# A change to a kernel

A Trainium2 kernel in raw Bass. Each change is traced through the code before it is run; then its result is given, and at the end why.

## The inputs

From the reference program:

~~~python
D_MODEL = 1024
BATCH = 1
SEQ = 256
DEPTH = 2
N_META = 16
BLK = 128
PAD = BLK - N_META
ROPE_THETA = 10000.0
EPS = 1e-6
NEG = -1e30
FOX_HEADS = 8
FOX_DH = 64
MLA_HEADS = 8
MLA_NOPE = 64
MLA_ROPE = 32
MLA_V = 64
MLA_QLORA = 384
MLA_KVLORA = 256
SWA_HEADS = 8
SWA_KV_HEADS = 2
SWA_DH = 64
WINDOW = 128
BRANCH_W = 512
N_BRANCH = 3
SPLIT_SIZES = (
    FOX_HEADS * FOX_DH, FOX_HEADS * FOX_DH, FOX_HEADS * FOX_DH, FOX_HEADS, BRANCH_W,
    MLA_QLORA, MLA_KVLORA, MLA_ROPE, BRANCH_W,
    SWA_HEADS * SWA_DH, SWA_KV_HEADS * SWA_DH, SWA_KV_HEADS * SWA_DH, BRANCH_W,
    N_BRANCH * D_MODEL,
)
N_IN = sum(SPLIT_SIZES)
MIX_W = D_MODEL // 4
N_BRANCH_2 = 4
CHUNK = 64
ROPE_BASE = 10000.0
CONV_K = 4
RET_HEADS = 4
RET_DK = MIX_W // RET_HEADS
RET_DV = MIX_W // RET_HEADS
SSD_HEADS = 4
SSD_P = MIX_W // SSD_HEADS
SSD_N = 128
SSD_GROUPS = 2
SSD_CONV_CH = MIX_W + 2 * SSD_GROUPS * SSD_N
GLA_HEADS = 4
GLA_DK = MIX_W // (2 * GLA_HEADS)
GLA_DV = MIX_W // GLA_HEADS
def setup_inputs(seed=0):
    out = dict(first_inputs(seed))
    for name, value in second_inputs(seed + 1).items():
        if name != "x":
            out[name + "_2"] = value
    return out
def setup_inputs(seed=0):
    import zlib
    import numpy as np
    out = dict(_drawn_inputs(seed))
    spreads = {}
    factors = {'norm_g': 3.106,
     'g_cq': 8.0,
     'g_ckv': 6.299,
     'sinks': 5.607,
     'ret_norm_g_2': 20.437,
     'ssd_conv_b_2': 3.099,
     'ssd_norm_g_2': 11.948,
     'gla_b_alpha_2': 3.5,
     'gla_norm_g_2': 21.0,
     'ml_conv_b_2': 7.532,
     'ml_b_i_2': 64.0,
     'ml_norm_g_2': 22.315,
     'final_norm_g_2': 7.742,
     'ffn_norm_g_2': 6.651}
    for name, (base, spread) in spreads.items():
        noise = np.random.default_rng([zlib.crc32(name.encode()), seed]).standard_normal(out[name].shape)
        drawn = base * np.exp(spread * noise) if base else spread * noise
        out[name] = jnp.asarray(drawn.astype(out[name].dtype))
    for name, factor in factors.items():
        out[name] = (out[name] * factor).astype(out[name].dtype)
    return out
~~~

## The kernel

This version passes the check below. Parts that the changes do not touch are left out, as marked.

~~~python
from contextlib import ExitStack
import numpy as np
import concourse.bass as bass
from concourse import mybir
F32 = mybir.dt.float32
F32R = mybir.dt.float32r
U32 = mybir.dt.uint32
ALU = mybir.AluOpType
ACT = mybir.ActivationFunctionType
AX = mybir.AxisListType
P = 128
D = 1024
KT = D // P
DEPTH = 2
META = 16
SEQ = 256
TA = META + SEQ
EPS = 1e-6
NEG = -1e30
THETA = 10000.0
SLOT = 2080
NSLOT = 4
NHIGH = 2
# ... lines 24 to 28 left out
EXPERTS = 8
# ... lines 30 to 35 left out
HALF = NF // 2
UPS = EXPERTS * HALF
TILES = 3 * UPS
def constants():
    f = np.float32
    cols, parts = {}, []
    def put(name, a):
        full = np.zeros((P, a.shape[1]), f)
        full[:a.shape[0]] = a
        at = sum(x.shape[1] for x in parts)
        cols[name] = (at, a.shape[1])
# ... lines 47 to 91 left out
def build(nc, a, consts, out, events):
    ccols, _, c_shared, c_first = constants()
    with ExitStack() as ctx:
        new = {}
        limit = nc.sbuf_bytes_remaining // 4 - 16
        n_low = (NSLOT + NHIGH) * SLOT + 2 * KT * TA
# ... lines 98 to 104 stand in the diff
            with nc.sbuf_tensor("memr_ring", [P, at_tail - at_ring], F32R) as memr_ring:
                pass
            with nc.sbuf_tensor("below_tail", [P, at_tail - at_ring], F32):
# ... lines 108 to 119 left out
        def carve(*shape):
            n = int(np.prod(shape))
            top[0] += n
            first = top[0] - n
            assert top[0] <= limit and (first >= n_low or top[0] <= n_low), (first, n, limit)
            if first < n_low:
                return shaped(mem_low[:, first:top[0]], shape)
            return shaped(mem_high[:, first - n_low:top[0] - n_low], shape)
        def carve_both(*shape):
            v = carve(*shape)
            lo = top[0] - int(np.prod(shape))
            if lo < n_low:
                return v, shaped(memr[:, lo:top[0]], shape)
            if lo >= at_tail:
                return shaped(mem_tail[:, lo - at_tail:top[0] - at_tail], shape), \
                    shaped(memr_tail[:, lo - at_tail:top[0] - at_tail], shape)
            return v, shaped(memr_ring[:, lo - at_ring:top[0] - at_ring], shape)
# ... lines 137 to 143 left out
        h, hl = carve_both(KT, TA)
        at_hh = top[0]
        hf, hh = high_places(KT, TA)
        assert top[0] == n_low
        x = carve(KT, TA)
# ... lines 149 to 155 stand in the diff
        asc = carve(4, TA)
        stat = carve(2, 16)
        mark = top[0] = -(-top[0] // 8) * 8
        def const(name, parts=P):
            at, n = ccols[name]
            if at < c_shared:
                return cs[0:parts, at:at + n]
            if at < c_first:
                return cs1[0:parts, at - c_shared:at - c_shared + n]
# ... lines 165 to 177 stand in the diff
        ptm = [carve(W2B) for _ in range(2)]
        ptx = [carve(TA) for _ in range(2)]
        assert top[0] <= at_sq + KT * TA
        late = asc.rearrange("p a b -> p (a b)")
# ... lines 182 to 226 left out
        raw, raw_r = map(list, zip(*[carve_both(2048) for _ in range(6)]))
# ... lines 228 to 258 left out
        banks = [ctx.enter_context(nc.psum_tensor(f"bank{i}", [P, 512], F32)) for i in range(8)]
        ACC = banks[0:2]
        SB = banks[2:4]
        TB = banks[4:6]
        XB = banks[6]
        OB = banks[7]
# ... lines 265 to 271 left out
        def sig(name, *key, by=1):
            s = family(name)
            counts[name] += by
            new[(name, *key)] = counts[name]
            value_of[0] = s, counts[name]
            return s, by
        def at(name, *key):
            return family(name), events.get((name, *key), 1)
# ... lines 280 to 286 left out
        tiles = []
# ... lines 288 to 292 left out
        def full(eng, *name):
            n = unit[name]
            eng.wait_ge(*at(f"acc_full{n % 2}", *name))
            return ACC[n % 2]
        def free(*name):
            n = unit[name]
            s = family(f"acc_free{n % 2}")
            value_of[0] = s, n // 2 + 1
            return s, 1
        def evacuated(*name):
            n = unit[name]
            return family(f"acc_free{n % 2}"), n // 2 + 1
        class Steps:
            def __init__(self, eng, own):
                self.eng, self.own, self.last = eng, own, None
            def __call__(self, ins, signal=None):
                s, by = signal or sig(self.own)
                ins.then_inc(s, by)
                self.last = value_of[0]
            def settle(self):
                if self.last:
                    self.eng.wait_ge(*self.last)
# ... lines 315 to 318 left out
        def pc(name, i=0, parts=P, at_=0):
            c, par_ = (pcol1[name][0] + i, par1) if name in pcol1 else (pcol2[name][0] + i, par2)
            return par_[at_:at_ + parts, c:c + 1]
# ... lines 322 to 345 left out
        n1, par1, pcol1 = len(param_dmas), par, pcol
        par, pcol = par2, pcol2
        vecs(layers("mix_g"), a["mix_norm_g_2"], 8)
        for nm in ("ret", "ssd", "gla", "ml"):
# ... lines 350 to 450 left out
        def mlp(pe, l):
# ... lines 452 to 462 left out
            for c, (f0, nf) in enumerate(STEPS):
                for f in range(nf):
                    F = f0 + f
# ... lines 466 to 471 left out
                    for m, k, i in order:
                        _, _, _, high, low = up_parts(F, m)
# ... lines 474 to 485 left out
        def transposes(pe, g):
# ... lines 487 to 493 left out
            for qt, (q0, nq) in enumerate(TT):
                if not q0 and c:
                    continue
                for kt in range(qt + 1):
                    k0, nk = TT[kt]
                    dst = (XB[0:nk, q0:q0 + nq], TB[g % 2][0:nk, q0 - META:q0 - META + nq],
# ... lines 500 to 519 left out
        def first_row(l):
            return META if l == DEPTH - 1 else 0
# ... lines 522 to 527 left out
        def down_tile(d):
            return 3 * d + 6 if d < UPS - 2 else TILES - UPS + d
# ... lines 530 to 659 left out
        def moe_act(act):
            A, cp = nc.scalar.activation, nc.scalar.copy
            for t in range(2):
                for c in range(2):
                    act.wait_ge(*at("htok_full", t, c))
                    cp(htok_h[:, t, 512 * c:512 * c + 512], YB[2 * t + c][:, :]).then_inc(*sig("htok_high", t, c))
            act.wait_ge(*at("top_diff"))
            A(route[:, 7, 0:2], route[:, 6, 0:2], ACT.Exp).then_inc(*sig("top_exp"))
            def high(p, n):
                act.wait_ge(family(f"m_raw{n % RAW}"), p * (16 * TILES // RAW) + 16 * (n // RAW + 1))
                act.wait_ge(*tile_done(p, n - HI))
                cp(hi_r[n % HI], raw[n % RAW]).then_inc(family("m_high"), 1)
# ... lines 672 to 675 left out
            def picked_out(p, e):
                for j in range(2):
                    act.wait_ge(family("m_picked"), p * 2 * EXPERTS + 2 * e + j + 1)
                    cp(picked[0:CAP, 512 * j:512 * j + 512], (XB, OB)[j][0:CAP, :]).then_inc(family("m_picked_out"), 1)
# ... lines 680 to 684 left out
            def y_high(p, e):
                act.wait_ge(*tile_done(p, down_tile(HALF * e + HALF - 1)))
                for j in range(2):
                    cp(ye_h[0:CAP, 512 * j:512 * j + 512], SB[j][0:CAP, :]).then_inc(family("m_y_high"), 1)
            def body(p):
                for s in range(UPS + 2):
# ... lines 691 to 693 left out
                    if s < UPS:
                        high(p, up_tile(s, 0))
                        if s == 0:
# ... lines 697 to 702 stand in the diff
                            .then_inc(family("m_tanh"), 1)
                    if c == 0 and e:
                        act.wait_ge(family("m_gt_full"), p * EXPERTS + e)
                        cp(gt_r[0:CAP, :], XB[0:CAP, 0:T]).then_inc(family("m_gt"), 1)
                    if c == 9 and e + 1 < EXPERTS:
                        picked_out(p, e + 1)
                    if c == 10 and e + 1 < EXPERTS:
                        expert_in(p, e + 1)
# ... lines 711 to 717 stand in the diff
            V = nc.vector
            S3, TS, TTn = V.scalar_tensor_tensor, V.tensor_scalar, V.tensor_tensor
# ... lines 720 to 747 left out
            for t in range(2):
                for c in range(2):
                    part = slice(512 * c, 512 * c + 512)
# ... lines 751 to 767 left out
            st(V.tensor_reduce(route[:, 15, 0:1], b[:, 0:8], AX.X, ALU.max), free("total"))
# ... lines 769 to 774 left out
            def low(p, n):
                dve.wait_ge(family("m_high"), p * TILES + n + 1)
                TTn(raw_r[n % RAW], raw[n % RAW], hi_f[n % HI], ALU.subtract).then_inc(family("m_split"), 1)
            def he_low(p, e, j):
# ... lines 779 to 781 left out
                TTn(he_l[e % 2][:, 4 * j:4 * j + 4, :], (XB, OB)[j][:, 0:4 * CAP].rearrange("p (k c) -> p k c", k=4),
                    he_f[e % 2][:, 4 * j:4 * j + 4, :], ALU.subtract).then_inc(family("m_he"), 1)
# ... lines 784 to 789 left out
            def y_low(p, e):
                for j in range(2):
                    part = slice(512 * j, 512 * j + 512)
                    dve.wait_ge(family("m_y_high"), p * 2 * EXPERTS + 2 * e + j + 1)
                    TTn(ye_l[0:CAP, part], SB[j][0:CAP, :], ye_f[0:CAP, part], ALU.subtract).then_inc(family("m_y_low"), 1)
            def add(p, e, r):
                dve.wait_ge(family("m_scattered"), p * 4 * EXPERTS + 4 * e + r + 1)
                v = x2[:, 2 * r:2 * r + 2, :]
                TTn(v, (XB, OB)[r % 2][:, :].rearrange("p (j c) -> p j c", j=2), v, ALU.add).then_inc(family("m_added"), 1)
            def body(p):
                place(p, 0)
                for s in range(UPS + 2):
# ... lines 802 to 804 left out
                    if s < UPS:
                        low(p, up_tile(s, 0))
                        if s == 0:
# ... lines 808 to 813 stand in the diff
                        S3(out=hid[2 + g % 2][0:CAP, 0:T], in0=hid[g % 2][0:CAP, 0:T], scalar=1.0,
                           in1=ACC[g % 2][0:CAP, 0:T], op0=ALU.add, op1=ALU.mult).then_inc(family("m_silu"), 1)
                        dve.wait_ge(family("m_silu"), p * UPS + g + 1)
                        S3(out=act_e[0:CAP, g % 2, :], in0=hid[2 + g % 2][0:CAP, 0:T],
                           scalar=slot_gate[0:CAP, g // HALF % 2:g // HALF % 2 + 1], in1=ACC[g % 2][0:CAP, T:2 * T], op0=ALU.mult, op1=ALU.mult).then_inc(family("m_hidden"), 1)
                    if s >= 2:
# ... lines 820 to 826 stand in the diff
                        place(p, e + 1)
                    if c == 10 and e + 1 < EXPERTS:
# ... lines 829 to 841 left out
        def _(pe):
            def open_group(name):
                n = unit[name] = len(unit)
                if n >= 2:
                    old = next(k for k, v in unit.items() if v == n - 2)
                    pe.wait_ge(*evacuated(*old))
                return ACC[n % 2]
            def gemm(name, mms, out, chunk=None):
                bank = open_group(name)
                key = fresh.pop() if fresh else None
                for i, (lhsT, rhs) in enumerate(mms):
                    if key is not None:
                        pe.wait_ge(*at("h_ready", key, i))
                    ins = pe.matmul(out(bank), lhsT, rhs, start=(i == 0), stop=(i == len(mms) - 1))
                ins.then_inc(*sig(f"acc_full{unit[name] % 2}", *name))
                if chunk is not None:
                    last_use[chunk] = (f"acc_full{unit[name] % 2}", *name)
# ... lines 859 to 863 left out
            def split_chunk(w, l, lo, hi):
                c = hi - lo
                return split_pieces(w[l][:, lo:hi], KT, c, (0, P, c) if c > P + 16 else (0, c))
            def split_pieces(src, kt, c, cuts):
# ... lines 868 to 871 left out
                high, low = hring_r[(len(splits) - 1) % NHIGH], wring_r[n % NSLOT]
                return n, first, *(v[:, 0:kt * c].rearrange("p (k c) -> p k c", k=kt) for v in (high, low))
            seen = [-1]
            def gemm3(name, ch, c0, m, operands, out, slots=tuple(range(KT)), key=None, src=(hh, hl)):
                n, first, high, low = ch
# ... lines 877 to 880 left out
                bank = open_group(name)
                key = fresh.pop() if fresh else key
                kinds = ((high, src[0], "h_high"), (high, src[1], "h_ready"), (low, src[0], None))
# ... lines 884 to 895 left out
                last_use[n] = event
                for i in range(first, tile + 1):
# ... lines 898 to 912 stand in the diff
                                w_, h_, event = kinds[i]
                                if event and name is names[0]:
                                    pe.wait_ge(*at(event, key, k))
                                ins = pe.matmul(bank[0:m, lo:n], w_[:, k, c0:c0 + m], h_[:, k, lo:n],
                                                start=(k == 0 and i == 0), stop=(k == KT - 1 and i == 2))
                        if part == (2,):
                            ins.then_inc(*sig(f"acc_full{unit[name] % 2}", *name))
                events_ = [(f"acc_full{unit[name] % 2}", *name) for name in names]
                last_use[ch[0]] = events_[1]
                for i in range(first, tile + 1):
                    if tiles[i][2] > cols[0]:
# ... lines 924 to 929 stand in the diff
                                start=(k == 0), stop=(k == KT - 1))
                if k == KT - 1:
                    ins.then_inc(*sig("sum_full", bank is OB, key))
            def feat3(name, ch, c0, m, n, lo=0, **kw):
                gemm3(name, ch, c0, m, lambda w_, h_: (w_, h_[:, lo:n]), lambda b: b[0:m, lo:n], **kw)
# ... lines 935 to 938 left out
            pe.wait_ge(*at("tables"))
            pe.wait_ge(*at("x_loaded", 2))
            xs = gates.rearrange("p a b -> p (a b)")
            for j in range(KT):
                bank = open_group(("xt", j))
# ... lines 944 to 946 left out
                ins.then_inc(*sig(f"acc_full{j % 2}", "xt", j))
            def rope2(name):
                pe.wait_ge(*evacuated(*name))
                gemm(("rot", *name), [(const("rot64"), asc[:, rope_no[name] % 2, 0:T])], lambda b: b[:, 0:T])
            def sum_squares(name, key, n, weights=None):
                bank = open_group(name)
                for k in range(KT):
                    pe.wait_ge(*at("squares", key, k))
# ... lines 955 to 957 left out
                fresh.append(key)
            def mix_sum(k):
# ... lines 960 to 978 stand in the diff
                        feat3(("z", l, 0), ch, 8, P, TA, lo=m0)
                for c in range(2):
                    ch = split_chunk(win, l, 1024 + 256 * c, 1280 + 256 * c)
                    for t, (t0, nt) in enumerate(TT):
                        tok3(("fv", l, t, c), ch, 0, 256, t0, nt)
                ch = split_chunk(win, l, 1672, 1928)
                for j in range(2):
# ... lines 986 to 996 stand in the diff
                    feat3(("z", l, 4 + j), ch, j % 2 * P, P, TA, lo=m0)
                    if j == 1:
                        if l == 0:
                            pe.wait_ge(*at("tables1"))
# ... lines 1001 to 1008 stand in the diff
                for j in range(4):
                    if j % 2 == 0:
                        ch = split_chunk(win, l, 3240 + j * P, 3240 + (j + 2) * P)
                    feat3(("wq", l, j), ch, j % 2 * P, P, TA, lo=m0)
# ... lines 1013 to 1025 left out
                for j in range(2):
                    feat3(("mr", l, j), ch, j * P, P, TA, lo=m0, slots=(0, 1, 2), key=None if j else ("low_rank", l, 0),
                          src=low_rank[1:])
# ... lines 1029 to 1034 left out
                for j in range(4):
                    feat3(("mk", l, j), ch, j * P, P, TA, slots=(3, 4), key=None if j else ("low_rank", l, 3),
                          src=low_rank[1:])
# ... lines 1038 to 1074 left out
                for j in range(KT):
                    if j % 2 == 0:
                        ch = split_chunk(a["w_out"], l, j * P, (j + 2) * P)
                    feat3(("wo", l, j), ch, j % 2 * P, P, TA, lo=m0, slots=[merged_slot(k) for k in range(KT)],
                          key=None if j else ("merged", l))
                    if l == DEPTH - 1:
                        if j == 0:
# ... lines 1082 to 1092 stand in the diff
                for t in range(2):
                    tok3((*name, t), ch, c0, m, t * P, P)
            def norm2(key):
                sum_squares(("ss2", key), key, T)
            win = a["w_in_2"]
            for l in range(DEPTH):
# ... lines 1099 to 1152 left out
                bank = open_group(("rt", l))
# ... lines 1154 to 1157 left out
                for t in range(2):
                    bank = open_group(("sxt", l, t))
# ... lines 1160 to 1208 left out
            for t in range(2):
                for c in range(2):
                    bank = open_group(("yt", t, c))
# ... lines 1212 to 1215 left out
        def _(sp):
            def ring_chunk(n):
                if n >= NSLOT:
                    sp.wait_ge(*at(*last_use[n - NSLOT]))
                for o, k, c, src in chunks[n]:
                    sp.dma_start(wring[n % NSLOT][:, o:o + k * c].rearrange("p (k c) -> p k c", k=k), src)\
                        .then_inc(*sig(f"w_loaded{n % NSLOT}", n, by=16))
            def mlp_step(c):
                f0, nf = STEPS[c]
                if c >= 3:
                    sp.wait_ge(*at("mlp_down", c - 3))
                lo, hi = f0 * P, (f0 + nf) * P
                for m, w in enumerate((a["ffn_w1_2"], a["ffn_w3_2"])):
                    sp.dma_start(mring[c % 3][:, 2048 * m:2048 * m + KT * nf * P].rearrange("p (k c) -> p k c", k=KT),
                                 w[0][:, lo:hi].rearrange("(k p) c -> p k c", p=P)).then_inc(*sig(f"mlp_w13_{c % 3}", c, by=16))
                sp.dma_start(mring[c % 3][:, 4096:4096 + nf * D].rearrange("p (k c) -> p k c", k=nf),
# ... lines 1232 to 1245 stand in the diff
                ring_chunk(n)
                if n >= params2_from[0]:
                    for dst, src in later[:6]:
                        sp.dma_start(dst, src, allow_slow_non_contiguous=True)\
                            .then_inc(*sig("mix_gains" if len(later) == len(param_dmas) - n1 else "params2", by=16))
                        later = later[1:]
            assert not later
            sp.wait_ge(*at("mix_done", 0))
# ... lines 1254 to 1257 left out
            sp.wait_ge(*at("up1", NF - 1))
# ... lines 1259 to 1261 left out
            for t in range(2):
                for c in range(2):
                    sp.wait_ge(*evacuated("yt", t, c))
                    sp.dma_start(out[0, t * P:(t + 1) * P, 512 * c:512 * c + 512], ytok[:, t, 512 * c:512 * c + 512])\
                        .then_inc(*sig("out_stored", by=16))
            sp.wait_ge(*at("out_stored"))
        @block.gpsimd
        def _(pool):
            pl = Steps(pool, "pool_own")
            pl(pool.memset(eps[:, 0:1], EPS))
# ... lines 1272 to 1277 stand in the diff
            for l in range(DEPTH):
                pool.wait_ge(*at("c_ready", l))
                for hd in range(HEADS):
                    pool.dma_start(kf[64:65, hd, :], tsc[hd:hd + 1, 3, :]).then_inc(*sig("c_moved", l, by=16))
# ... lines 1282 to 1285 left out
            pool.wait_ge(*at("pt_act", 24 * DEPTH - 1))
            pool.wait_ge(*at("o_full", 12 * DEPTH - 1))
            pool.dma_start(cs2, consts[:, c_first:c_all]).then_inc(*sig("tables2", by=16))
# ... lines 1289 to 1292 left out
            pool.wait_ge(*at("merged", DEPTH - 1, KT - 1))
# ... lines 1294 to 1297 left out
            for v in (agla, xbc[:, :, 0:3], mqk[:, :, 0:3], rows):
                pl(pool.memset(v, 0.0), sig("memory_set2", 1) if v is rows else None)
                pl.settle()
        @block.scalar
        def _(act):
# ... lines 1303 to 1309 stand in the diff
                s_, _, _ = tiles[i]
                if s_ < NHIGH:
# ... lines 1312 to 1314 left out
            def high_parts(until, done=None):
                while high_no[0] < until and (done is None or freed_by(high_no[0]) <= done):
# ... lines 1317 to 1324 left out
                    raw, high = (v[:, 0:kt * c].rearrange("p (k c) -> p k c", k=kt)[:, :, c0:c1]
                                 for v in (wring[n % NSLOT], hring_r[s_ % NHIGH]))
                    cp(high, raw).then_inc(*sig("w_high", i))
            def ahead(*name):
                cast_before[name] = high_no[0]
                if name in tile_of:
                    tile = tile_of[name]
                    high_parts(min(tile + 1 + AHEAD, min(e for e in phase_end[2:] if e > tile)), tile)
            def follow(*name):
                full(act, *name)
                cast_before[name] = high_no[0]
                if tile_use[tile_of[name]][1:] == name:
                    ahead(*name)
            def high_tile(key, k, src, slot, n, lo=0):
                st.settle()
                cp(hh[:, slot, lo:n], src[:, lo:n]).then_inc(*sig("h_high", key, k))
            def high_h(key, n):
                for k in range(KT):
                    act.wait_ge(*at("h_raw", key, k))
                    cp(hh[:, k, 0:n], h[:, k, 0:n]).then_inc(*sig("h_high", key, k))
            act.wait_ge(*at("memory_set"))
            def squares(key, src, n, ready, group=None, lo=0, then=None):
                for k in range(KT):
                    if group:
                        follow(*group(k))
                    act.wait_ge(*ready(k))
                    if k == 0:
                        st(A(stat[0:1, 1, 14:15], eps[0:1, 0:1], ACT.Sqrt))
# ... lines 1353 to 1358 stand in the diff
                   sig("root_done", slot, key))
            def root(name, slot, dim, n=TA, least=0, lo=0):
# ... lines 1361 to 1373 stand in the diff
                    ahead("z", l, j)
                for nm, dst, lo in (("fq", qf, m0), ("fk", kf, 0)):
                    for j in range(4):
                        b = full(act, nm, l, j)
# ... lines 1378 to 1383 left out
                    if nm == "fq":
                        act.wait_ge(*evacuated("ff", l))
# ... lines 1386 to 1389 left out
                for c in range(2):
                    for t, (t0, nt) in enumerate(TT):
                        b = full(act, "fv", l, t, c)
                        st(cp(vf[0:nt, t, 256 * c:256 * c + 256], b[0:nt, 0:256]), free("fv", l, t, c))
# ... lines 1394 to 1412 stand in the diff
                    name = "low_rank", l, i // 3 * 3
                    act.wait_ge(*at("h_raw", name, i % 3))
                    st(cp(low_rank[1][:, i, :], cqkv[:, i, :]), sig("h_high", name, i % 3))
# ... lines 1416 to 1509 left out
            for l in range(DEPTH):
# ... lines 1511 to 1593 left out
                def up_high(F, m):
# ... lines 1595 to 1601 left out
                    c, raw, _, high, _ = up_parts(F, m)
# ... lines 1603 to 1622 left out
                if l == 0:
# ... lines 1624 to 1626 left out
                    for F in range(NF):
# ... lines 1628 to 1630 left out
                        else:
                            act.wait_ge(*at("h_ready", ("ffn", l), KT - 1))
# ... lines 1633 to 1639 left out
            for t in range(2):
                for c in range(2):
                    b = full(act, "yt", t, c)
                    cp(ytok[:, t, 512 * c:512 * c + 512], b[:, :]).then_inc(*free("yt", t, c))
        @block.vector
        def _(dve):
# ... lines 1646 to 1662 stand in the diff
                st(V.reciprocal(rstd[:, slot, d0 + lo:n], rstd[:, slot, d0 + lo:n]))
                st.settle()
                for i, k in enumerate(tiles):
                    st(V.scalar_tensor_tensor(out=dst[:, k, lo:n - d0], in0=src[:, k, d0 + lo:n], scalar=pc(gcol, i),
                                              in1=rstd[:, slot, d0 + lo:n], op0=ALU.mult, op1=ALU.mult),
                       done(i) if done else None)
                if then:
                    for k in tiles:
                        then(k)
            def low_tile(key, k, src, slot, n, lo=0):
                dve.wait_ge(*at("h_high", key, k))
                st(V.tensor_tensor(hl[:, slot, lo:n], src[:, lo:n], hf[:, slot, lo:n], ALU.subtract), sig("h_ready", key, k))
            def low_h(key, k, n):
                dve.wait_ge(*at("h_high", key, k))
                st(V.tensor_tensor(hl[:, k, 0:n], h[:, k, 0:n], hf[:, k, 0:n], ALU.subtract), sig("h_ready", key, k))
            low_no = [0]
            def low_until(until):
                while low_no[0] < until:
# ... lines 1681 to 1685 left out
                    raw, high, low = (v[:, 0:kt * c].rearrange("p (k c) -> p k c", k=kt)[:, :, c0:c1]
                                      for v in (wring[n % NSLOT], hring[s_ % NHIGH], wring_r[n % NSLOT]))
                    st(V.tensor_tensor(low, raw, high, ALU.subtract), sig("w_split", i))
            def low_after(*name):
                low_until(cast_before.get(name, 0))
            def ready(*name):
                low_until(tile_of.get(name, -1) + 1)
                return full(dve, *name)
            def low_up(F, m):
                dve.wait_ge(*at("up_high", F, m))
                _, raw, high, _, low = up_parts(F, m)
                st(V.tensor_tensor(low, raw, high, ALU.subtract), sig("up_split", F, m))
            def silu_tile(l, j):
                b = ready("z", l, j)
                dve.wait_ge(*at("z_tanh", l, j))
                lo = first_row(l)
                st(V.scalar_tensor_tensor(out=zs[:, j, lo:], in0=zs[:, j, lo:], scalar=1.0, in1=b[:, lo:TA],
# ... lines 1703 to 1712 stand in the diff
                st.settle()
                if l:
# ... lines 1715 to 1725 left out
                st(V.tensor_tensor_scan(tsc[0:8, 2, :], const("ones", 8)[:, 0:1].broadcast_to((8, TA)),
                                        tsc[0:8, 3, :], 0.0, ALU.mult, ALU.add))
                for c in range(2):
                    low_after("fv", l, 2, c)
                st.settle()
# ... lines 1731 to 1738 stand in the diff
                    b = ready(*name)
                    st.settle()
                    st(V.tensor_tensor(tsc[0:m, 0, c0:], mat_src[:, c0:], cos[:, c0:], ALU.mult))
# ... lines 1742 to 1755 left out
                for i in range(5):
                    name = "low_rank", l, i // 3 * 3
                    dve.wait_ge(*at("h_high", name, i % 3))
# ... lines 1759 to 1846 left out
                for n in range(3):
                    for j in range(KT):
                        b = ready("br", l, n, j)
                        if n == 0 and j == 0:
                            dve.wait_ge(*evacuated("g", l, 23))
                        st.settle()
                        dst = sq[:, j, m0:] if n == 0 else tsc[:, j % 4, m0:]
# ... lines 1854 to 1866 left out
                if l == DEPTH - 1:
                    dve.wait_ge(*at("mix_gains"))
                    c, c_ = pcol2["final_mix_g"][0], pcol2["mix_g0"][0]
                    st(V.tensor_tensor(par2[:, c:c + 8], fg, par2[:, c_:c_ + 8], ALU.mult))
                for j in range(8):
# ... lines 1872 to 1877 stand in the diff
                dve.wait_ge(*at("params2"))
                st.settle()
                for nm, n in (("ret_g", 2), ("gla_g", 2), ("ml_g", 2), ("d", 2)):
# ... lines 1881 to 1883 left out
            def norm2(key, g, out_sig, then=None, summed=True):
                dve.wait_ge(*(at("root_done", 0, key) if summed else evacuated("ss2", key)))
# ... lines 1886 to 1906 left out
            def conv_sum(l, j):
                src, nm, jj = (xbc[:, j, :], "ssd", j) if j < 6 else (mqk[:, j - 6, :], "ml", j - 6)
# ... lines 1909 to 1919 left out
                st(V.tensor_tensor_scan(dst, const("ones")[n0:n1_, 0:1].broadcast_to((n1_ - n0, T)), src, 0.0,
                                        ALU.mult, op))
            def pair_done(l, pair):
                m, p = ORDER2[pair // 2], pair % 2
                dve.wait_ge(*at("o2_full", 8 * l + pair))
                dst = o2[:, 2 * m + p, :]
# ... lines 1926 to 2203 left out
~~~

## The check

Each version is built for the chip and then run in the instruction-level simulator with its race detector on. The run must end, and the outputs must be finite and agree with the reference within bounds. A version can fail by a data race, a semaphore race, a deadlock, NaN or inf, wrong values, a read of memory that it has not written, or a refusal by the build. The simulator fills memory that was never written with NaN and refuses most reads of bytes that still belong to an earlier tile.

## Change 1, to the kernel above

~~~diff
--- before.py
+++ after.py
@@ -98,7 +98,7 @@
         with nc.sbuf_tensor("memr", [P, n_low], F32R) as memr:
             pass
         mem_low = ctx.enter_context(nc.sbuf_tensor("mem_low", [P, n_low], F32))
-        at_ring = -(-(n_low + 2 * KT * TA + 2 * TA + 2 + c_shared + 80 + 8 * TA + 32) // 8) * 8
+        at_ring = -(-(n_low + 2 * KT * TA + 2 * TA + 4 + c_shared + 80 + 8 * TA + 32) // 8) * 8
         first_block = max(c_first - c_shared + 36 * TA, 6144 + NF * SEQ)
         at_tail = -(-(at_ring + first_block + sum(n for _, n in ccols.values()) - c_first + 620) // 8) * 8
         with nc.sbuf_tensor("below_ring", [P, at_ring - n_low], F32):
@@ -149,7 +149,7 @@
         at_sq = top[0]
         sq = carve(KT, TA)
         rstd = carve(2, TA)
-        eps = carve(2)
+        eps = carve(4)
         cs = carve(c_shared)
         par = carve(80)
         tsc = carve(4, TA)
@@ -165,13 +165,14 @@
             return cs2[0:parts, at - c_first:at - c_first + n]
         cs1 = carve(c_first - c_shared)
         gates, gates_r = carve_both(24, TA)
-        zs = carve(12, TA)
+        zs, zs_r = carve_both(12, TA)
         after_z = top[0] = mark + first_block
         qf, kf = carve(HEADS, TA), carve(HEADS, TA)
         qm, km = carve(HEADS, TA), carve(HEADS, TA)
         qw, kw = carve(HEADS, TA), carve(2, TA)
         vf, vm, vw = carve(3, 512), carve(3, 512), carve(3, P)
         cqkv = gates[:, 0:5, :]
+        raw1 = gates_r[:, 16:24, :].bitcast(F32), gates_r[:, 16:24, :], zs_r[:, 0:8, :]
         low_rank = gates_r[:, 5:10, :].bitcast(F32), gates_r[:, 5:10, :], gates_r[:, 10:15, :]
         top[0] = at_sq
         sm = [carve(432) for _ in range(2)]
@@ -697,6 +698,9 @@
                             picked_out(p, 0)
                             expert_in(p, 0)
                         high(p, up_tile(s, 1))
+                    if s == UPS:
+                        high(p, down_tile(UPS - 2))
+                        high(p, down_tile(UPS - 1))
                     if 1 <= s <= UPS:
                         act.wait_ge(*tile_done(p, up_tile(s - 1, 1)))
                         A(hid[(s - 1) % 2][0:CAP, 0:T], ACC[(s - 1) % 2][0:CAP, 0:T], ACT.Tanh, scale=0.5)\
@@ -711,7 +715,8 @@
                     if s >= 2:
                         act.wait_ge(family("m_turned"), p * UPS + s - 1)
                         cp(act_h[:, s % 2, :], TB[s % 2][:, 0:2 * CAP]).then_inc(family("m_act_high"), 1)
-                        high(p, down_tile(s - 2))
+                        if s < UPS:
+                            high(p, down_tile(s - 2))
                 y_high(p, EXPERTS - 1)
             turns(act, body)
         def moe_dve(dve, st):
@@ -808,6 +813,9 @@
                             he_low(p, 0, 0)
                             he_low(p, 0, 1)
                         low(p, up_tile(s, 1))
+                    if s == UPS:
+                        low(p, down_tile(UPS - 2))
+                        low(p, down_tile(UPS - 1))
                     if 1 <= s <= UPS:
                         g = s - 1
                         dve.wait_ge(family("m_tanh"), p * UPS + g + 1)
@@ -820,7 +828,8 @@
                         dve.wait_ge(family("m_act_high"), p * UPS + s - 1)
                         TTn(act_l[:, s % 2, :], TB[s % 2][:, 0:2 * CAP], act_f[:, s % 2, :], ALU.subtract)\
                             .then_inc(family("m_act"), 1)
-                        low(p, down_tile(s - 2))
+                        if s < UPS:
+                            low(p, down_tile(s - 2))
                     if 4 <= c < 8 and e:
                         add(p, e - 1, c - 4)
                     if c == 4 and e + 1 < EXPERTS:
@@ -898,15 +907,17 @@
                     if tiles[i][2] > c0:
                         tile_use[i] = event
                 tile_of[name] = tile
-            def gemm3_two(names, ch, cols, m, lo, n, key):
+            def gemm3_two(names, ch, cols, m, lo, n, key, src=(hh, hl), between=None):
                 first, high, low = ch[1:]
                 tile = max(i for i in range(first, len(tiles)) if tiles[i][1] < cols[1] + m)
                 for i in range(seen[0] + 1, tile + 1):
                     pe.wait_ge(*at("w_split", i))
                 seen[0] = tile
                 two = [open_group(name) for name in names]
-                kinds = ((high, hh, "h_high"), (low, hh, None), (high, hl, "h_ready"))
+                kinds = ((high, src[0], "h_high"), (low, src[0], None), (high, src[1], "h_ready"))
                 for part in ((0, 1), (2,)):
+                    if part == (2,) and between:
+                        between()
                     for name, bank, c0 in zip(names, two, cols):
                         for k in range(KT):
                             for i in part:
@@ -924,6 +935,10 @@
                         tile_use[i] = events_[0] if tiles[i][2] <= cols[1] else events_[1]
                 for name, c0 in zip(names, cols):
                     tile_of[name] = max(i for i in range(first, len(tiles)) if tiles[i][1] < c0 + m)
+            def total(bank, key, acc, n):
+                pe.wait_ge(*at("squares_added", key, bank is OB))
+                pe.matmul(bank[:, 0:n], const("ones"), acc[:, 0:n], start=True, stop=True)\
+                    .then_inc(*sig("sum_full", bank is OB, key))
             def square_sum(bank, key, k, n, lo=0, weights=None):
                 pe.wait_ge(*at("squares", key, k))
                 ins = pe.matmul(bank[:, lo:n], weights(k) if weights else const("ones"), sq[:, k, lo:n],
@@ -960,19 +975,25 @@
                 square_sum(XB, ("mix", 0), k, T, 0, lambda k: pc("final_w", k).broadcast_to((P, P)))
                 square_sum(OB, ("mix", 0), k, T)
             for l in range(DEPTH):
+                win, m0 = a["w_in"], first_row(l)
+                ch = split_chunk(win, l, 2056, 2312)
+                gemm3_two((("cq", l, 0), ("cq", l, 1)), ch, (0, P), P, m0, TA, ("raw", l), raw1[1:],
+                          (lambda: total(XB, ("raw", l), sq[:, 0, :], TA)) if l else None)
+                ch = split_chunk(win, l, 2312, 2568)
+                feat3(("cq", l, 2), ch, 0, P, TA, lo=m0, src=raw1[1:])
                 if l == 0:
-                    for k in range(KT):
-                        square_sum(XB, l, k, TA)
-                win, m0 = a["w_in"], first_row(l)
+                    pe.wait_ge(*at("tables_rest"))
+                    total(XB, ("raw", l), sq[:, 0, :], TA)
+                feat3(("cq", l, 3), ch, P, P, TA, src=raw1[1:])
+                ch = split_chunk(win, l, 2568, 2728)
+                feat3(("cq", l, 4), ch, 0, P, TA, src=raw1[1:])
+                feat3(("kr", l), ch, P, 32, TA, src=raw1[1:])
                 for nm, lo in (("fq", 0), ("fk", 512)):
                     for j in range(4):
                         if j % 2 == 0:
                             ch = split_chunk(win, l, lo + j * P, lo + (j + 2) * P)
-                        if nm == "fq" and j < 2:
-                            if j:
-                                gemm3_two((("fq", l, 0), ("fq", l, 1)), ch, (0, P), P, m0, TA, l)
-                            continue
-                        feat3((nm, l, j), ch, j % 2 * P, P, TA, lo=m0 if nm == "fq" else 0)
+                        feat3((nm, l, j), ch, j % 2 * P, P, TA, lo=m0 if nm == "fq" else 0,
+                              key=l if nm == "fq" and j == 0 else None)
                     if nm == "fq":
                         ch = split_chunk(win, l, 1536, 1672)
                         feat3(("ff", l), ch, 0, 8, TA)
@@ -986,11 +1007,6 @@
                     feat3(("z", l, 1 + j), ch, j * P, P, TA, lo=m0)
                 ch = split_chunk(win, l, 1928, 2056)
                 feat3(("z", l, 3), ch, 0, P, TA, lo=m0)
-                for j in range(5):
-                    if j % 2 == 0:
-                        ch = split_chunk(win, l, 2056 + j * P, min(2056 + (j + 2) * P, 2728))
-                    feat3(("cq", l, j), ch, j % 2 * P, P, TA, lo=m0 if j < 3 else 0)
-                feat3(("kr", l), ch, P, 32, TA)
                 for j in range(4):
                     if j % 2 == 0:
                         ch = split_chunk(win, l, 2728 + j * P, 2728 + (j + 2) * P)
@@ -1001,8 +1017,11 @@
                         pe.wait_ge(*evacuated("kr", l))
                         gemm(("krr", l), [(const("rot32", 32)[:, 0:32], asc[0:32, 3, :])], lambda b: b[0:32, 0:TA])
                         pe.wait_ge(*evacuated("cq", l, 4))
-                        gemm(("sscq", l), [(const("ones"), sq[:, k, m0:]) for k in range(3)], lambda b: b[:, m0:TA])
-                        gemm(("ssckv", l), [(const("ones"), sq[:, k, :]) for k in (3, 4)], lambda b: b[:, 0:TA])
+                        least = [eps[:, i:i + 1].broadcast_to((P, P)) for i in (2, 3)]
+                        gemm(("sscq", l), [(const("ones"), qw[:, k, m0:]) for k in range(3)] + [(least[0], sq[:, 0, m0:])],
+                             lambda b: b[:, m0:TA])
+                        gemm(("ssckv", l), [(const("ones"), qw[:, k, :]) for k in (3, 4)] + [(least[1], sq[:, 0, :])],
+                             lambda b: b[:, 0:TA])
                 def rope_group(name, m, mat, lo=m0):
                     pe.wait_ge(*evacuated(*name))
                     gemm(("rot", *name), [(const(mat, m), asc[0:m, rope_no[name] % 2, lo:])], lambda b: b[0:m, lo:TA])
@@ -1082,11 +1101,7 @@
                             pe.wait_ge(*at("final_w"))
                         else:
                             mix_sum(j - 1)
-                    elif j:
-                        square_sum(XB, l + 1, j - 1, TA)
-                if l < DEPTH - 1:
-                    square_sum(XB, l + 1, KT - 1, TA)
-                else:
+                if l == DEPTH - 1:
                     mix_sum(KT - 1)
                 phase_end.append(len(tiles))
             def tok(name, ch, c0, m):
@@ -1232,14 +1247,16 @@
                              a["ffn_w2_2"][0][lo:hi, :].rearrange("(k p) c -> p k c", p=P))\
                     .then_inc(*sig(f"mlp_w2_{c % 3}", c, by=16))
             xs = gates.rearrange("p a b -> p (a b)")
+            sp.dma_start(cs[:, 0:P], consts[:, 0:P]).then_inc(*sig("tables", by=16))
             sp.dma_start(xs[0:META, 0:D], a["meta_tokens"]).then_inc(*sig("x_loaded", 0, by=16))
             for t in range(2):
                 sp.dma_start(xs[:, (t + 1) * D:(t + 2) * D], a["x"][0, t * P:(t + 1) * P, :])\
                     .then_inc(*sig("x_loaded", t + 1, by=16))
-            sp.dma_start(cs, consts[:, 0:c_shared]).then_inc(*sig("tables", by=16))
             mid = chunks_before_ffn[0]
             later = param_dmas[n1:]
             for n in range(mid):
+                if n == 1:
+                    sp.dma_start(cs[:, P:c_shared], consts[:, P:c_shared]).then_inc(*sig("tables_rest", by=16))
                 if n == params2_from[0]:
                     sp.wait_ge(*at("o_full", 12 * DEPTH - 1))
                     sp.wait_ge(*at("y_ready", 12 * DEPTH - 1))
@@ -1272,6 +1289,9 @@
             pl.settle()
             pl(pool.memset(eps[:, 1:2], EPS * EPS))
             pl.settle()
+            for i, n in ((2, 384), (3, 256)):
+                pl(pool.memset(eps[:, i:i + 1], EPS * n / D))
+                pl.settle()
             pl(pool.memset(stat[:, :, :], 0.0))
             pl.settle()
             pl(pool.memset(qf[64:65, :, :], 1.0), sig("memory_set"))
@@ -1303,7 +1323,7 @@
             A, cp = nc.scalar.activation, nc.scalar.copy
             st = Steps(act, "act_own")
             for i, (dst, src) in enumerate(param_dmas[:n1]):
-                act.dma_start(dst, src, allow_slow_non_contiguous=True).then_inc(*sig("params", i, by=16))
+                act.dma_start(dst, src, allow_slow_non_contiguous=True).then_inc(*sig("params" if i else "norm_gains", i, by=16))
             act.dma_start(cs1, consts[:, c_shared:c_first]).then_inc(*sig("tables1", by=16))
             high_no = [0]
             def freed_by(i):
@@ -1353,6 +1373,12 @@
                     st(A(sq[:, k, lo:n], src[:, k, lo:n], ACT.Square), sig("squares", key, k))
                     if then:
                         then(k)
+            def raw_and_square(key, raw, gain, src, k, n):
+                if k == 0:
+                    st(A(stat[0:1, 1, 14:15], eps[0:1, 0:1], ACT.Sqrt))
+                if raw is not None:
+                    st(A(raw[1][:, k, 0:n], src[:, k, 0:n], ACT.Identity, scale=pc(gain, k)), sig("h_high", key, k))
+                st(A(sq[:, k, 0:n], src[:, k, 0:n], ACT.Square), sig("squares", key, k))
             def root_of_sum(bank, key, slot, n, least=0):
                 act.wait_ge(*at("sum_full", bank is OB, key))
                 st(A(rstd[:, slot, 0:n], bank[:, 0:n], ACT.Sqrt, bias=eps[:, least:least + 1], scale=1.0 / D),
@@ -1361,13 +1387,37 @@
                 b = full(act, *name)
                 st(A(rstd[:, slot, lo:n], b[:, lo:n], ACT.Sqrt, bias=eps[:, least:least + 1], scale=1.0 / dim), free(*name))
             for l in range(DEPTH):
-                squares(l, x, TA, lambda k: evacuated("wo", l - 1, k) if l else evacuated("xt", k),
-                        (lambda k: ("wo", l - 1, k)) if l else None)
+                if l == 0:
+                    act.wait_ge(*at("norm_gains", 0))
+                for k in range(KT):
+                    if l:
+                        full(act, "wo", l - 1, k)
+                        if k < KT - 1:
+                            follow("wo", l - 1, k)
+                    act.wait_ge(*(evacuated("wo", l - 1, k) if l else evacuated("xt", k)))
+                    raw_and_square(("raw", l), raw1, f"norm_g{l}", x, k, TA)
+                    if l and k == KT - 1:
+                        follow("wo", l - 1, k)
                 if l == 0:
                     high_parts(AHEAD)
-                root_of_sum(XB, l, 0, TA)
-                high_h(l, TA)
                 m0 = first_row(l)
+                def high_some(tiles):
+                    for k in tiles:
+                        act.wait_ge(*at("h_raw", l, k))
+                        cp(hh[:, k, :], h[:, k, :]).then_inc(*sig("h_high", l, k))
+                if l:
+                    root_of_sum(XB, ("raw", l), 0, TA)
+                for j in range(5):
+                    b = full(act, "cq", l, j)
+                    lo = m0 if j < 3 else 0
+                    st(cp(cqkv[:, j, lo:], b[:, lo:TA]))
+                    st(A(qw[:, j, lo:], b[:, lo:TA], ACT.Square), free("cq", l, j))
+                    ahead("cq", l, j)
+                    if l == 0 and j == 2:
+                        root_of_sum(XB, ("raw", l), 0, TA)
+                    if j >= 3:
+                        high_some(range(4 * j - 12, 4 * j - 8))
+                follow("kr", l)
                 def z_tile(j):
                     b = full(act, "z", l, j)
                     st(A(zs[:, j, m0:], b[:, m0:TA], ACT.Tanh, scale=0.5), sig("z_tanh", l, j))
@@ -1394,19 +1444,10 @@
                     ahead("fv", l, 2, c)
                 for j in range(1, 4):
                     z_tile(j)
-                for j in range(5):
-                    b = full(act, "cq", l, j)
-                    lo = m0 if j < 3 else 0
-                    st(cp(cqkv[:, j, lo:], b[:, lo:TA]))
-                    st(A(sq[:, j, lo:], b[:, lo:TA], ACT.Square), free("cq", l, j))
-                    ahead("cq", l, j)
-                b = full(act, "kr", l)
-                st(cp(asc[0:32, 3, :], b[0:32, 0:TA]), free("kr", l))
-                ahead("kr", l)
                 z_tile(4)
                 z_tile(5)
-                root(("sscq", l), 0, 384, lo=m0)
-                root(("ssckv", l), 1, 256)
+                root(("sscq", l), 0, 384, lo=m0, least=1)
+                root(("ssckv", l), 1, 256, least=1)
                 z_tile(6)
                 z_tile(7)
                 for i in range(5):
@@ -1646,17 +1687,23 @@
             V = nc.vector
             st = Steps(dve, "dve_own")
             dve.wait_ge(*at("memory_set"))
+            fg, fw = (par1[:, pcol1[name][0]:pcol1[name][0] + 8] for name in ("final_g", "final_w"))
+            def raw_low(key, raw, gain, src, k, n):
+                dve.wait_ge(*at("h_high", key, k))
+                st(V.scalar_tensor_tensor(out=raw[2][:, k, 0:n], in0=src[:, k, 0:n], scalar=pc(gain, k),
+                                          in1=raw[0][:, k, 0:n], op0=ALU.mult, op1=ALU.subtract), sig("h_ready", key, k))
+            def add_square(key, k, n):
+                dve.wait_ge(*at("squares", key, k))
+                if k:
+                    st.settle()
+                    st(V.tensor_tensor(sq[:, 0, 0:n], sq[:, 0, 0:n], sq[:, k, 0:n], ALU.add),
+                       sig("squares_added", key, False) if k == KT - 1 else None)
             for j in range(KT):
                 b = full(dve, "xt", j)
                 st(V.tensor_copy(x[:, j, :], b[:, 0:TA]), free("xt", j))
-            dve.wait_ge(*at("params", n1 - 1))
-            for l in range(DEPTH):
-                c = pcol1[f"negsink{l}"][0]
-                st(V.tensor_scalar(par1[:, c:c + 8], par1[:, c - 8:c], -1.0, None, ALU.mult))
-            fg, fw = (par1[:, pcol1[name][0]:pcol1[name][0] + 8] for name in ("final_g", "final_w"))
-            st(V.tensor_tensor(fw, fg, fg, ALU.mult))
-            st.settle()
-            st(V.tensor_scalar(fw, fw, EPS, None, ALU.add), sig("final_w"))
+            dve.wait_ge(*at("norm_gains", 0))
+            for k in range(KT):
+                raw_low(("raw", 0), raw1, "norm_g0", x, k, TA)
             def normalise(root, slot, gcol, src, dst, tiles, done, n=TA, d0=0, lo=0, then=None):
                 dve.wait_ge(*root)
                 st.settle()
@@ -1703,10 +1750,32 @@
                                           op0=ALU.add, op1=ALU.mult), free("z", l, j))
                 low_after("z", l, j)
             low_until(AHEAD - 1)
+            for k in range(KT):
+                add_square(("raw", 0), k, TA)
             for l in range(DEPTH):
                 m0 = first_row(l)
-                normalise(at("root_done", 0, l), 0, f"norm_g{l}", x, h, range(KT), lambda k: sig("h_raw", l, k),
-                          then=lambda k: low_h(l, k, TA))
+                if l == 0:
+                    low_after("cq", l, 0)
+                    low_after("cq", l, 1)
+                normalise(at("root_done", 0, ("raw", l)), 0, f"norm_g{l}", x, h, range(KT), lambda k: sig("h_raw", l, k))
+                low_after("cq", l, 0)
+                low_after("cq", l, 1)
+                for j in (2, 3):
+                    for k in range(4 * j - 8, 4 * j - 4):
+                        low_h(l, k, TA)
+                    low_after("cq", l, j)
+                low_after("cq", l, 4)
+                if l == 0:
+                    dve.wait_ge(*at("params", n1 - 1))
+                    for i in range(DEPTH):
+                        c = pcol1[f"negsink{i}"][0]
+                        st(V.tensor_scalar(par1[:, c:c + 8], par1[:, c - 8:c], -1.0, None, ALU.mult))
+                    st(V.tensor_tensor(fw, fg, fg, ALU.mult))
+                    st.settle()
+                    st(V.tensor_scalar(fw, fw, EPS, None, ALU.add), sig("final_w"))
+                b = ready("kr", l)
+                st(V.tensor_tensor(asc[0:32, 3, :], b[0:32, 0:TA], rstd[0:32, 0, :], ALU.mult), free("kr", l))
+                low_after("kr", l)
                 for j in range(4):
                     low_after("fq", l, j)
                 b = ready("ff", l)
@@ -1731,8 +1800,6 @@
                 st(V.tensor_scalar(tsc[0:8, 3, :], tsc[0:8, 2, :], -(64 ** 0.5), None, ALU.mult), sig("c_ready", l))
                 for j in range(1, 4):
                     silu_tile(l, j)
-                for j in range(5):
-                    low_after("cq", l, j)
                 silu_tile(l, 4)
                 silu_tile(l, 5)
                 def rope(name, m, cos, sin, mat_src, outs, done, c0=m0):
@@ -1872,6 +1939,10 @@
                     b = ready("wo", l, j)
                     st(V.scalar_tensor_tensor(out=x[:, j, m0:], in0=b[:, m0:TA], scalar=0.5, in1=x[:, j, m0:],
                                               op0=ALU.mult, op1=ALU.add), free("wo", l, j))
+                    if l < DEPTH - 1:
+                        for k in range(max(j - 1, 0), j if j < KT - 1 else KT):
+                            raw_low(("raw", l + 1), raw1, f"norm_g{l + 1}", x, k, TA)
+                            add_square(("raw", l + 1), k, TA)
                     low_after("wo", l, j)
             S3, TS, TTn = V.scalar_tensor_tensor, V.tensor_scalar, V.tensor_tensor
             def scaled_gains(l):
~~~

### Trace

1. Inventory, in diff order.
- `at_ring` gains 2 and `eps` grows to 4 columns. `zs` gains view `zs_r`; `raw1` names gates slots 16:24 and zs slots 0:8.
- MoE: ACT `high` and DVE `low` for the last two down tiles move to `s == UPS`.
- `gemm3_two` gains `src` and `between`; `total` sums one pre-added tile into XB or OB.
- PE: cq/kr move ahead of fq and read `raw1`; sscq/ssckv read `qw` and `sq[:, 0]` with `eps` 2 and 3. XB square sums for `l + 1` leave the wo loop.
- SP: `tables` is cut into `tables` and `tables_rest`. Pool: two memsets. ACT: `norm_gains` takes the first parameter DMA.
- ACT: `raw_and_square`, early cq evacuation, `high_some`. DVE: `raw_low`, `add_square`, kr scaling, later parameter work.

2. Space. `eps = carve(4)` adds two floats, and so does the `at_ring` formula: `2 * TA + 4`. The carved sum and formula still match, then both round to 8. Growth is at most 8 floats (32 bytes). `carve_both(12, TA)` starts above `at_ring` and takes the `memr_ring` branch, over the same bytes. This closes.

3. Algebra. With r² = 1/(S/D + EPS), S the sum of x², the wanted value is raw·r / sqrt(mean(raw²)·r² + EPS) = raw / sqrt(mean(raw²) + EPS·S/D + EPS²). The extra product gives `EPS * n / D` times S; `scale=1.0/dim` turns it into EPS·S/D, and `least=1` selects EPS². For n=384 and 256 the columns are 2 and 3, as memset. kr has no later norm and gets `rstd[0:32, 0, :]` explicitly. The values agree.

4. Could raw1 overlap live data? At l=0, xs ends at column 3·1024 = 3072; slot 16 starts at 4352. `cqkv` covers gates 0:5, over the loaded x, but ACT has waited for every `evacuated("xt", k)`. At l=1, gates and zs feed DVE products before wo; ACT writes gates slot 16+k after `evacuated("wo", 0, k)`, and DVE writes zs after the merges, behind its wait on h_high k, which ACT signals only after that evacuation. Later writes of zs come from `z_tile` after `full` of z; PE completes kr before z, and the Trainium skill's TensorE page says matmuls complete in program order. No conflict.

5. Startup at l=0. ACT waits `norm_gains`, then Identity with a [P,1] scale to F32R, signal h_high, Square, signal squares. DVE waits h_high k and writes `raw_low`. For k=0 `add_square` only waits; for k=1..7 it settles and adds into `sq[:, 0]`; k=7 signals `squares_added`, key False. `total(XB, ...)` asks `bank is OB` = False: the same key. SP issues `tables_rest` before chunk 1 and PE waits on it before total reads ones. That columns 0:P are the transpose constant and that DMA 0 holds norm_g stands in omitted lines; nothing printed contradicts it.

6. Could the moved cq order deadlock? Chunks give tiles 0,1 / 2,3 / 4,5. `ahead` records `cast_before` before casting, up to tile+1+AHEAD. AHEAD's value is omitted; the printed start lowers AHEAD-1. Try 3.
- DVE lowers tiles 0,1 for the pair, then `low_after` cq0 and cq1: 3 tiles, then 1+3 = 4. cq2 (tile 2) runs; total and root follow; normalise proceeds.
- `low_h` 0..3 waits for ACT after cq3, which needs tile 3: already lowered.
- `low_after("cq", 0, 2)` reaches 2+3 = 5; `low_h` 4..7 waits for cq4, needing tile 4: lowered. Tile 4 reuses chunk 0's high slot, freed by tile 1, and cq1 was followed by its ahead.
- kr needs tile 5; cq3's ahead reaches 7, and `low_after("cq", l, 4)` covers it.
With a larger AHEAD more is requested, subject to freeing. A value of 2 would stop at cq3; the omitted definition decides that.

7. Layer boundary. DVE at wo j=0 has an empty range, j=1 handles k=0, j=6 handles k=5, j=7 handles 6 and 7. ACT's h_high k needs evacuation k, already issued by DVE. `follow("wo", 0, 7)` comes after raw 7; its `cast_before` includes T+1 and T+2 from wo6's ahead, T being wo7's tile. DVE lowers both, PE's pair starts, and total runs between its parts with all squares added. Then cq2 needs T+3, cast by wo7's ahead and lowered by `low_after("cq", 1, 0)`; cq3 needs T+4, supplied at cq1. No cycle with three ahead.

8. h aliases hl, hf aliases hh. At l=1 DVE writes h after root_done; this follows total, which PE runs behind all wo matmuls, so hl is no longer read. ACT's `high_some` waits h_raw per tile, `low_h` waits h_high, and fq takes `key=l` for both signals. XB is overwritten after squares_added, later than the old first square. Ordered.

9. `sq[:, 0]` lifetime. It must survive until ssckv. The overlays sm, ptm and ptx at `at_sq` formerly had to spare cq squares in `sq` until that same product. No printed write intervenes between the raw sum and z5. `qw` has 8 slots, 5 used; PE reads it in sscq/ssckv before wq, so a rotated wq write comes later. Layer 0's attention reads of qw precede wo. `rstd` slot 0: DVE reads it for kr, signals free; PE waits `evacuated("kr")` before krr, then sscq, then ACT overwrites. Closed.

10. Signals. kr's bank free moves from ACT to DVE with the same count n//2+1; cq4's is in the other bank. Only DVE frees kr, and the next occupant waits for it. `params` loses its first increment, but the recorded final value follows through `sig`. ACT reading norm_g1 comes long after DVE's `params` wait and kr release. The low-rank products use F32R views as before; `least` is F32 with F32 `sq`, legal for TensorE, and eps was set before memory_set.

11. MoE. Down tile UPS-3 is index TILES-3 at s=UPS-1. At s=UPS come TILES-2 and TILES-1, the same order on ACT and DVE, so `m_high` and `m_split` counts match. With two high slots, TILES-1 would need TILES-3 done, whose activation was made at s=UPS-1; it does not need the tanh now behind it. More slots need earlier tiles.

12. Forecast. No printed line shows a fault. The riskiest access is cq3's weight tile before `low_h`, closed by `low_after("cq", l, 1)` given three tiles ahead; next is the gain read after `norm_gains`. A pass is expected, with residual doubt in the omitted AHEAD, parameter order and table layout.

Verdict before the run: it passes the check (chance of passing: 82 in 100).

### Result

The version passed the check.

## Why change 1 passed

A near version failed with a semaphore race:

~~~text
SemaphoreRace: Activation (I-18851) waits for semaphore $190 params >= 16, which can be met by Activation (I-18841) (incremented it to 16) and also by Activation (I-18847) (incremented it to 112): on hardware the wait may pass after either.
~~~

From that version to this one:

~~~diff
--- before.py
+++ after.py
@@ -1019,7 +1019,7 @@
                         pe.wait_ge(*evacuated("cq", l, 4))
                         least = [eps[:, i:i + 1].broadcast_to((P, P)) for i in (2, 3)]
-                        gemm(("sscq", l), [(const("ones"), sq[:, 1 + k, m0:]) for k in range(3)] + [(least[0], sq[:, 0, m0:])],
+                        gemm(("sscq", l), [(const("ones"), qw[:, k, m0:]) for k in range(3)] + [(least[0], sq[:, 0, m0:])],
                              lambda b: b[:, m0:TA])
-                        gemm(("ssckv", l), [(const("ones"), sq[:, 1 + k, :]) for k in (3, 4)] + [(least[1], sq[:, 0, :])],
+                        gemm(("ssckv", l), [(const("ones"), qw[:, k, :]) for k in (3, 4)] + [(least[1], sq[:, 0, :])],
                              lambda b: b[:, 0:TA])
                 def rope_group(name, m, mat, lo=m0):
@@ -1324,5 +1324,5 @@
             st = Steps(act, "act_own")
             for i, (dst, src) in enumerate(param_dmas[:n1]):
-                act.dma_start(dst, src, allow_slow_non_contiguous=True).then_inc(*sig("params", i, by=16))
+                act.dma_start(dst, src, allow_slow_non_contiguous=True).then_inc(*sig("params" if i else "norm_gains", i, by=16))
             act.dma_start(cs1, consts[:, c_shared:c_first]).then_inc(*sig("tables1", by=16))
             high_no = [0]
@@ -1389,5 +1389,5 @@
             for l in range(DEPTH):
                 if l == 0:
-                    act.wait_ge(*at("params", 0))
+                    act.wait_ge(*at("norm_gains", 0))
                 for k in range(KT):
                     if l:
@@ -1412,5 +1412,5 @@
                     lo = m0 if j < 3 else 0
                     st(cp(cqkv[:, j, lo:], b[:, lo:TA]))
-                    st(A(sq[:, 1 + j, lo:], b[:, lo:TA], ACT.Square), free("cq", l, j))
+                    st(A(qw[:, j, lo:], b[:, lo:TA], ACT.Square), free("cq", l, j))
                     ahead("cq", l, j)
                     if l == 0 and j == 2:
@@ -1702,5 +1702,5 @@
                 b = full(dve, "xt", j)
                 st(V.tensor_copy(x[:, j, :], b[:, 0:TA]), free("xt", j))
-            dve.wait_ge(*at("params", 0))
+            dve.wait_ge(*at("norm_gains", 0))
             for k in range(KT):
                 raw_low(("raw", 0), raw1, "norm_g0", x, k, TA)
~~~

The place most easily broken was the first gain read. ACT and DVE now need norm_g0 long before all parameters have landed. In the near version both waited `at("params", 0)`, that is params >= 16, while the loop put every one of the first n1 DMAs on that same semaphore. The message says the wait can be met by I-18841 (to 16) and also by I-18847 (to 112): seven increments of 16, the seventh ordered neither after the wait nor after the increment that the wait counted.

The Trainium skill's DMA page gives the chip's reason: with DMAs in flight on one semaphore, a later one's early engine completions can fill the count, so the gains may be partly unlanded.

This version signals `"params" if i else "norm_gains"`, so only DMA 0 increments `norm_gains`, and both engines wait `at("norm_gains", 0)`. The remaining `params` is awaited at its last value, `at("params", n1 - 1)`, which needs all of its increments. The rule comes from the message and the skill page.

The `sq[:, 1 + j, lo:]` to `qw` lines also differ. The message does not concern them, and what they would have caused is not run.

The trace in hindsight. The forecast was right. Step 10 should have decided it, but says only that "`params` loses its first increment, but the recorded final value follows". It never states that 16 on a shared semaphore is an ambiguous wait when a later increment is ordered neither after the wait nor after the increment it counts. Step 12 ranks "the gain read after `norm_gains`" second, without that reason.

Step 8 asserts more than the printed lines show: "h aliases hl, hf aliases hh". The code has `h, hl = carve_both(KT, TA)` and `hf, hh = high_places(KT, TA)`, so the first half holds. The second rests on `high_places`, whose body is left out, so it is unproved rather than false.

Steps 6 and 7 guess AHEAD as 3; the pass settles that the real value does not deadlock. Step 5's table layout and DMA 0 contents, step 9's overlays and step 11's slot count also rested on left-out lines.

To carry over. When a change waits for one early DMA of a batch sharing a semaphore, check that each later DMA's increment is ordered after the wait or after the increments that the wait counts; otherwise an intermediate multiple of 16 does not name one transfer.
